# A change to a kernel

A Trainium2 kernel in Tile for eight cores. Each change is traced through the code before it is run; then its result is given, and at the end why.

## The inputs

From the reference program:

~~~python
D_MODEL = 2048
BATCH = 1
SEQ = 256
DEPTH = 1
CHUNK = 64
N_META = 16
EPS = 1e-6
D_SC = D_MODEL
SC_KERNEL = 3
MB_EXPAND = 2
D_INNER = MB_EXPAND * D_MODEL
MB_HEADDIM = 64
MB_HEADS = D_INNER // MB_HEADDIM
MB_GROUPS = 8
MB_STATE = 128
MB_CONV = 4
D_BC = MB_GROUPS * MB_STATE
D_XBC = D_INNER + 2 * D_BC
N_BRANCH = 2
D_FF = 5504
FFN_KERNEL = 3
IN_SIZES = (D_SC, D_SC, D_SC, D_INNER, D_XBC, MB_HEADS, N_BRANCH * D_MODEL)
D_IN_PROJ = 3 * D_SC + D_INNER + D_XBC + MB_HEADS + N_BRANCH * D_MODEL
kernel_name = "hybrid_shortconv_ssd_gated_block"
_drawn_inputs = setup_float32
def setup_float32(seed: int = 0) -> dict:
    key = jax.random.key(0)
    ks = jax.random.split(key, 24)
    f32 = jnp.float32
    nrm = lambda k, shape, s: jax.random.normal(k, shape, f32) * s
    x = nrm(ks[0], (BATCH, SEQ, D_MODEL), 1.0)
    meta_tokens = nrm(ks[1], (N_META, D_MODEL), 1.0)
    norm1_g = 1.0 + nrm(ks[2], (DEPTH, D_MODEL), 0.05)
    w_in = nrm(ks[3], (DEPTH, D_MODEL, D_IN_PROJ), D_MODEL ** -0.5)
    b_gate = nrm(ks[4], (DEPTH, N_BRANCH * D_MODEL), 0.1)
    sc_conv_w = nrm(ks[5], (DEPTH, SC_KERNEL, D_SC), SC_KERNEL ** -0.5)
    mb_conv_w = nrm(ks[6], (DEPTH, MB_CONV, D_XBC), MB_CONV ** -0.5)
    mb_conv_b = nrm(ks[7], (DEPTH, D_XBC), 0.01)
    dt0 = jnp.exp(jax.random.uniform(ks[8], (DEPTH, MB_HEADS), f32)
                  * (math.log(0.1) - math.log(0.001)) + math.log(0.001))
    dt_bias = dt0 + jnp.log(-jnp.expm1(-dt0))
    a_log = jnp.log(jax.random.uniform(ks[9], (DEPTH, MB_HEADS), f32, 1.0, 16.0))
    d_skip = 1.0 + nrm(ks[10], (DEPTH, MB_HEADS), 0.1)
    mb_norm_g = 1.0 + nrm(ks[11], (DEPTH, D_INNER), 0.05)
    w_a = nrm(ks[12], (DEPTH, D_SC, D_MODEL), D_SC ** -0.5)
    w_m = nrm(ks[13], (DEPTH, D_INNER, D_MODEL), D_INNER ** -0.5)
    w_o = nrm(ks[14], (DEPTH, D_MODEL, D_MODEL), D_MODEL ** -0.5)
    norm2_g = 1.0 + nrm(ks[15], (DEPTH, D_MODEL), 0.05)
    w_up = nrm(ks[16], (DEPTH, D_MODEL, 2 * D_FF), D_MODEL ** -0.5)
    ffn_conv_w = nrm(ks[17], (DEPTH, FFN_KERNEL, D_FF), FFN_KERNEL ** -0.5)
    ffn_conv_b = nrm(ks[18], (DEPTH, D_FF), 0.01)
    w_down = nrm(ks[19], (DEPTH, D_FF, D_MODEL), D_FF ** -0.5)
    normf_g = 1.0 + nrm(ks[20], (D_MODEL,), 0.05)
    return {"x": x, "meta_tokens": meta_tokens, "norm1_g": norm1_g, "w_in": w_in,
            "b_gate": b_gate, "sc_conv_w": sc_conv_w, "mb_conv_w": mb_conv_w,
            "mb_conv_b": mb_conv_b, "dt_bias": dt_bias, "a_log": a_log, "d_skip": d_skip,
            "mb_norm_g": mb_norm_g, "w_a": w_a, "w_m": w_m, "w_o": w_o, "norm2_g": norm2_g,
            "w_up": w_up, "ffn_conv_w": ffn_conv_w, "ffn_conv_b": ffn_conv_b,
            "w_down": w_down, "normf_g": normf_g}
def setup_float32(seed=0):
    import zlib
    import numpy as np
    out = dict(_drawn_inputs(seed))
    spreads = {}
    factors = {'mb_conv_b': 8.0, 'ffn_conv_b': 8.0}
    for name, (base, spread) in spreads.items():
        noise = np.random.default_rng([zlib.crc32(name.encode()), seed]).standard_normal(out[name].shape)
        drawn = base * np.exp(spread * noise) if base else spread * noise
        out[name] = __import__('jax').numpy.asarray(drawn.astype(out[name].dtype))
    for name, factor in factors.items():
        out[name] = (out[name] * factor).astype(out[name].dtype)
    return out
def setup_inputs():
    return {k: jnp.asarray(v).astype(jnp.bfloat16) for k, v in setup_float32(0).items()}
~~~

## The kernel

This version passes the check below. Parts that the changes do not touch are left out, as marked.

~~~python
from contextlib import ExitStack
import concourse.bass as bass
from concourse import mybir
from concourse.masks import make_identity
C8 = ("core_a", "core_b", "hbm")
BF = mybir.dt.bfloat16
F32 = mybir.dt.float32
I32 = mybir.dt.int32
AL = mybir.AluOpType
AF = mybir.ActivationFunctionType
GROUPS = [list(range(8))]
EPS = 1e-6
D = 2048
KT = 16
def input_shard_spec():
    return {
        "w_a": (None, None, C8),
        "w_m": (None, None, C8),
        "w_o": (None, C8, None),
        "w_down": (None, C8, None),
        "sc_conv_w": (None, None, C8),
        "ffn_conv_w": (None, None, C8),
# ... lines 23 to 28 left out
def kernel(tc, ins, outs):
    nc = tc.nc
    out = outs[0]
    V, S, P, T = nc.vector, nc.scalar, nc.gpsimd, nc.tensor
    es = ExitStack()
    with es:
        wp = es.enter_context(tc.sbuf_pool(name="wp", bufs=1))
        cp = es.enter_context(tc.sbuf_pool(name="cp", bufs=1))
        tp = es.enter_context(tc.sbuf_pool(name="tp", bufs=2))
        dp = es.enter_context(tc.tile_pool(name="dp", bufs=1, space=bass.MemoryType.DRAM))
        pp = es.enter_context(tc.psum_pool(name="pp", bufs=4))
        def acc():
            return pp.tile([128, 512], F32, name="acc", tag="acc", bufs=4)
        def tps(shape, dtype):
            return pp.tile(shape, dtype, name="tps", tag="tps", bufs=2)
        def tf(shape=(128, 288)):
            return tp.tile(list(shape), F32, name="tf", tag="tf", bufs=4)
        def tb(shape=(128, 288)):
            return tp.tile(list(shape), BF, name="tb", tag="tb", bufs=6)
        def yacc():
            return pp.tile([128, 512], F32, name="yps", tag="yps", bufs=2)
        def rsqrt(dst, x, t):
            V.tensor_scalar(dst.bitcast(I32), x.bitcast(I32), -0.5, 1597463007.0, AL.mult, AL.add)
            for _ in range(2):
                V.tensor_tensor(t, dst, dst, AL.mult)
                V.scalar_tensor_tensor(t, x, -0.5, t, AL.mult, AL.mult)
                V.scalar_tensor_tensor(dst, t, 1.5, dst, AL.add, AL.mult)
        def xchg(dst, src, stream, **kw):
            with tc.collective(replica_groups=GROUPS, shared_outs=[dst], sems=1, stream=stream) as cc:
                (recv,) = cc.sems
                inc = cc.remote_dma_broadcast_einops(dst, src, remote_sem=recv, **kw)
                cc.wait_inc(recv, inc, acquire=[dst])
        def bcast(dst, src, pat, stream):
            xchg(dst, src, stream, repeat=pat)
        def a2a(dst, src, pat, stream):
            xchg(dst, src, stream, rearrange=pat)
        def rsc(dst, src, stream, pat, **kw):
            with tc.collective(replica_groups=GROUPS, shared_outs=[dst], shared_ins=[src], sems=1, stream=stream) as cc:
                (recv,) = cc.sems
                inc = cc.remote_dma_broadcast_einops(dst, src, remote_sem=recv, reduce=pat, op=AL.add, **kw)
                cc.wait_inc(recv, inc, acquire=[dst], acquire_for_writing=[src])
        def kload(t, src, k0, k1, step):
            for q in range(k0, k1, step):
                nc.sync.dma_start(out=t[:, q:q + step, :], in_=src[:, q:q + step, :])
        def wtile(shape, name, off):
            return wp.tile(shape, BF, name=name, offset=off)
        EO = 93184
# ... lines 76 to 80 left out
        def xload(b):
            for h in range(2):
                nc.sync.dma_start(out=xt[:, b, h * 1024:(h + 1) * 1024],
                                  in_=ins["x"][0, b * 128:(b + 1) * 128, h * 1024:(h + 1) * 1024])
        xload(0)
        r1 = cp.tile([128, 128], BF, name="r1")
        r2 = cp.tile([128, 128], BF, name="r2")
        V.memset(r1[:], 0.0)
        g1r = cp.tile([16, 128], BF, name="g1r")
        S.dma_start(out=g1r[:], in_=ins["norm1_g"][0].rearrange("(k p) -> k p", p=128))
        ident = cp.tile([128, 128], BF, name="ident")
        make_identity(nc, ident[:])
        epst = cp.tile([128, 1], F32, name="epst")
        V.memset(epst[:], EPS)
        dum = cp.tile([128, 1], F32, name="dum")
        S.activation(dum[:], epst[:], AF.Sqrt)
        ones = cp.tile([128, 128], BF, name="ones")
# ... lines 98 to 110 left out
        d8 = cp.tile([8, 3], BF, name="d8")
# ... lines 112 to 118 left out
        def wload(name, off, n, col):
            t = wtile([128, 16, n], name, off)
            kload(t, wv[:, :, bass.ds(pid_s * n + col, n)], 0, 16, 4 if n == 256 else 8)
            return t
# ... lines 123 to 131 left out
        wc = wload("wc", 16384, 256, 2048)
        wh = wload("wh", 24576, 256, 4096)
        wb = wload("wb", 32768, 256, 0)
        wga = wload("wga", 68608, 256, 16448)
        wgm = wload("wgm", 76800, 256, 18496)
        ss = cp.tile([128, 24], F32, name="ss")
        rs = cp.tile([128, 4], F32, name="rs")
        xnT = wtile([128, 16, 272], "xnT", 136512)
        p1 = cp.tile([128, 58], F32, name="p1")
        V.memset(ss[:], 1.0)
        def sq_a(src, n, c, lo, hi):
            S.activation(sqa[0:n, lo:hi], src[:, lo:hi], AF.Square, accum_out=ss[0:n, c:c + 1])
        def sq_v(src, n, c, lo, hi):
            V.scalar_tensor_tensor(sqa[0:n, lo:hi], src[:, lo:hi], 1.0, src[:, lo:hi], AL.mult, AL.mult,
                                   accum_out=ss[0:n, c:c + 1])
        dgx = cp.tile([128, 2, 128], BF, name="dgx")
# ... lines 148 to 161 left out
        ET = mybir.EngineType
        d8f = cp.tile([8, 4], F32, name="d8f")
        def root_s(i, c):
            S.activation(rs[:, i:i + 1], ss[:, c + 4:c + 5], AF.Sqrt, bias=epst[:], scale=1.0 / D)
        def root_v(i):
            V.reciprocal(rs[:, i:i + 1], rs[:, i:i + 1])
        def xdiag(b):
            V.tensor_scalar(dgx[:, b, :], ident[:], rs[:, 2 * b:2 * b + 1], None, AL.mult)
        def dummies(n):
            for i in range(n):
                T.matmul(wdum[:, 0:128], ones[:], ones[:], start=True, stop=True)
        with tc.manual_schedule(engines={ET.PE, ET.Activation, ET.DVE}):
            sq_a(mt[:], 16, 8, 0, 1024)
            V.scalar_tensor_tensor(mq[:, 0:1024], mt[:, 1024:2048], 1.0, mt[:, 1024:2048], AL.mult, AL.mult,
                                   accum_out=ss[0:16, 9:10])
            pg1 = tps([128, 16], BF)
            T.transpose(pg1[:], g1r[:], ident[0:16, 0:16])
            V.tensor_copy(p1[:, 0:16], pg1[:])
            V.tensor_reduce(ss[:, 12:13], ss[:, 8:10], mybir.AxisListType.X, AL.add)
            sq_a(x0, 128, 0, 0, 576)
            sq_v(x0, 128, 1, 576, 1024)
# ... lines 183 to 186 left out
            dg = cp.tile([16, 16], BF, name="dg")
            V.tensor_scalar(dg[:], ident[0:16, 0:16], rs[0:16, 1:2], None, AL.mult)
            V.tensor_reduce(ss[:, 4:5], ss[:, 0:4], mybir.AxisListType.X, AL.add)
            dummies(22)
            pm = tps([128, 16, 16], F32)
            for k in range(16):
                T.matmul(pm[:, k, :], mt[:, k * 128:(k + 1) * 128], dg[:], start=True, stop=True)
            root_s(0, 0)
            root_v(0)
            dummies(4)
            xdiag(0)
            V.tensor_tensor(xnT[:, :, 0:16], pm[:], p1[:, 0:16].unsqueeze(2).to_broadcast([128, 16, 16]), AL.mult)
            xtrans(0)
            sq_a(x1, 128, 16, 0, 512)
            sq_v(x1, 128, 17, 512, 1024)
            sq_a(x1, 128, 18, 1024, 1536)
            sq_v(x1, 128, 19, 1536, 2048)
            V.tensor_reduce(ss[:, 20:21], ss[:, 16:20], mybir.AxisListType.X, AL.add)
            root_s(2, 16)
            root_v(2)
            xdiag(1)
            pxs = [acc() for _ in range(4)]
            def xs_part(lo, hi, k0, k1):
                for k in range(k0, k1):
                    for j in range(4):
                        T.matmul(pxs[j][:, lo:hi], wxs[:, k, j * 128:(j + 1) * 128], xnT[:, k, lo:hi],
                                 start=k == 0, stop=k == 15)
            xs_part(0, 144, 0, 11)
            xtrans(1)
            xs_part(0, 144, 11, 16)
            pdt = tps([128, 512], F32)
            for k in range(16):
                g = 32 * (k % 4)
                T.matmul(pdt[g:g + 8, 0:272], wdt[:, k, :], xnT[:, k, :], start=k < 4, stop=k >= 12,
                         tile_position=(0, g))
            pt = tps([128, 128], BF)
            T.transpose(pt[:], r1[:], ident[:])
            V.tensor_copy(p1[:, 16:46], pt[:, 0:30])
            V.tensor_copy(p1[:, 48:58], pt[:, 32:42])
            xs_part(144, 272, 0, 4)
            for j in range(4):
                for k in range(4, 16):
                    T.matmul(pxs[j][:, 144:272], wxs[:, k, j * 128:(j + 1) * 128], xnT[:, k, 144:272],
                             start=False, stop=k == 15)
            V.memset(d8f[:], 0.0)
            identf = cp.tile([8, 8], F32, name="identf")
            V.tensor_copy(identf[:], ident[0:8, 0:8])
            blk = cp.tile([128, 8, 16], F32, name="blk")
            sel8 = cp.tile([128, 8], BF, name="sel8")
            V.tensor_tensor(sel8[:], ident[:, 0:8], ident[:, 32:40], AL.add)
            V.tensor_tensor(sel8[:], sel8[:], ident[:, 64:72], AL.add)
            t16 = cp.tile([128, 16], F32, name="t16")
            V.tensor_reduce(t16[:], ident[:].rearrange("p (c i) -> p i c", i=16), mybir.AxisListType.X, AL.add)
            selc = cp.tile([128, 8, 128], BF, name="selc")
            P.memset(selc[:], 0.0)
# ... lines 242 to 245 left out
        spl = cp.tile([128, 272], BF, name="spl")
        P.memset(spl[:], 0.0)
        cmask = cp.tile([128, 272], BF, name="cmask")
        P.memset(cmask[:], 1.0)
        for o2, n in ((0, 128), (128, 128), (256, 16)):
            P.affine_select(out=cmask[:, o2:o2 + n], in_=cmask[:, o2:o2 + n], pattern=[[1, n]], compare_op=AL.is_ge, fill=0.0,
                            base=0, channel_multiplier=-1)
        sel = cp.tile([128, 8, 128], BF, name="sel")
        P.tensor_copy(sel[:], sel8[:].unsqueeze(2).to_broadcast([128, 8, 128]))
        xsT = cp.tile([128, 4, 272], BF, name="xsT")
        bct = cp.tile([128, 2, 272], BF, name="bct")
        def conv_silu(ps, dst, wi, wstep, bi):
            a = tf()
            S.activation(a[:, 0:272], ps, AF.Copy, scale=p1[:, wi + 3 * wstep:wi + 3 * wstep + 1])
            for k in (2, 1, 0):
                d = 3 - k
                V.scalar_tensor_tensor(a[:, d:272], ps[:, 0:272 - d], p1[:, wi + k * wstep:wi + k * wstep + 1], a[:, d:272],
                                       AL.mult, AL.add)
            S.activation(dst, a[:, 0:272], AF.Silu, bias=cbias[:, bi - 40:bi - 39])
        V.tensor_copy(d8f[:, 0:3], d8[:])
        S.activation(d8f[:, 3:4], d8f[:, 1:2], AF.Exp)
        dv = cp.tile([8, 272], F32, name="dv")
        du = cp.tile([8, 272], F32, name="du")
        dtT = cp.tile([8, 272], F32, name="dtT")
        acT = cp.tile([8, 272], F32, name="acT")
        one8 = cp.tile([8, 272], F32, name="one8")
        V.memset(one8[:], 1.0)
        V.tensor_scalar(dv[:], pdt[0:8, 0:272], d8f[:, 0:1], None, AL.add)
        for g in (32, 64, 96):
            V.tensor_tensor(dv[:], pdt[g:g + 8, 0:272], dv[:], AL.add)
        V.scalar_tensor_tensor(du[:], dv[:], -1.0, dv[:], AL.mult, AL.min)
        S.activation(du[:], du[:], AF.Exp)
        S.activation(du[:], du[:], AF.Ln, bias=1.0)
        cbias = cp.tile([128, 6], F32, name="cbias")
        S.activation(cbias[0:8, 0:6], du[:, 0:6], AF.Copy)
        S.activation(cbias[:], p1[:, 40:46], AF.Copy)
        V.scalar_tensor_tensor(dtT[:], dv[:], 0.0, du[:], AL.max, AL.add)
        V.tensor_scalar(dv[:], dtT[:], d8f[:, 3:4], -1.0, AL.mult, AL.mult)
        V.tensor_tensor_scan(acT[:], one8[:], dv[:], 0.0, AL.mult, AL.add)
        P.tensor_copy(spl[0:8, :], acT[:])
        P.tensor_tensor(du[:], acT[:], spl[0:8, :], AL.subtract)
        P.tensor_copy(spl[32:40, :], du[:])
        spm = cp.tile([8, 272], BF, name="spm")
# ... lines 289 to 291 left out
        P.tensor_copy(r2[0:1, 0:1], spl[64:65, 0:1])
        P.memset(r2[:], 0.0)
        P.dma_start(out=r2[0:16, :], in_=ins["norm2_g"][0].rearrange("(k p) -> k p", p=128))
        for i in range(2):
            P.dma_start(out=r2[16 + 2 * i:18 + 2 * i, :],
                        in_=ins["b_gate"][0, bass.ds(pid_g * 256 + 2048 * i, 256)].rearrange("(j p) -> j p", p=128))
        fw, fb = ins["ffn_conv_w"], ins["ffn_conv_b"]
        for k in range(3):
            P.dma_start(out=r2[24 + 6 * k:29 + 6 * k, :], in_=fw[0, k, 0:640].rearrange("(j p) -> j p", p=128))
            P.dma_start(out=r2[29 + 6 * k:30 + 6 * k, 0:48], in_=fw[0, k:k + 1, 640:688])
        P.dma_start(out=r2[42:47, :], in_=fb[0, 0:640].rearrange("(j p) -> j p", p=128))
        P.dma_start(out=r2[47:48, 0:48], in_=fb[0:1, 640:688])
        halo = dp.tile([8, 2, D], BF, name="halo")
        P.dma_start(out=halo[0], in_=ins["meta_tokens"][14:16, :])
        P.dma_start(out=halo[1:8], in_=ins["x"][0, 0:112, :].rearrange("(s i) d -> s i d", i=16)[:, 14:16, :])
        gfr = cp.tile([8, 256], BF, name="gfr")
        P.dma_start(out=gfr[:], in_=ins["normf_g"].rearrange("(c f) -> c f", c=8))
        gsel = cp.tile([8, 8, 16], BF, name="gsel")
        P.tensor_copy(gsel[:], ident[0:8, 0:8].unsqueeze(2).to_broadcast([8, 8, 16]))
        xrT = cp.tile([128, 2, 16, 18], BF, name="xrT")
        xrs = []
        for b in range(2):
            xr = wp.tile([18, D], BF, name="xr%d" % b, offset=119040 + 4608 * b)
            P.tensor_copy(xr[0:1, 0:1], spl[64:65, 0:1])
            if b == 0:
                P.dma_start(out=xr[0:2, :], in_=halo[bass.ds(pid_g, 1)].rearrange("o i d -> (o i) d"))
                P.dma_start(out=xr[2:18, :], in_=ins["x"][0, bass.ds(pid_g * 16, 16), :])
            else:
                P.dma_start(out=xr[:], in_=ins["x"][0, bass.ds(pid_g * 16 + 126, 18), :])
            xrs.append(xr)
        for j in range(4):
            conv_silu(pxs[j][:, 0:272], xsT[:, j, :], 16 + j, 4, 40 + j)
        def proj(w, c0, lo, hi=272, ps=None):
            ps = ps or acc()
            for k in range(16):
                T.matmul(ps[:, 0:hi - lo], w[:, k, c0:c0 + 128], xnT[:, k, lo:hi], start=k == 0, stop=k == 15)
            return ps
        def xdt_prep():
            xdt = cp.tile([128, 3, 512], BF, name="xdt")
            for c in range(3):
                n = 128 if c < 2 else 16
                pn = tps([128, 512], BF)
                for j in range(4):
                    T.transpose(pn[0:n, j * 128:(j + 1) * 128], xsT[:, j, c * 128:c * 128 + n], ident[:])
                V.tensor_tensor(xdt[0:n, c, :].rearrange("p (h q) -> p h q", q=64),
                                pn[0:n, :].rearrange("p (h q) -> p h q", q=64),
                                dts[c][0:n].unsqueeze(2).to_broadcast([n, 8, 64]), AL.mult)
            return xdt
        def prep():
            r8 = cp.tile([8, 64], F32, name="r8")
            V.memset(r8[:], 1.0)
            V.tensor_scalar(r8[:], r8[:], d8f[:, 2:3], None, AL.mult)
            pd8 = tps([64, 8], F32)
            T.transpose(pd8[:], r8[:], identf[:])
            dsk = cp.tile([128, 4], F32, name="dsk")
            for i in range(2):
                V.tensor_copy(dsk[64 * i:64 * i + 64, :], pd8[:].rearrange("p (j t) -> p t j", t=2)[:, i, :])
            sc = cp.tile([128, 6, 8], F32, name="sc")
            V.memset(sc[:], 0.0)
            pst = tps([128, 6, 8], F32)
            for i, src in enumerate((dtT, acT)):
                for c in range(2):
                    T.transpose(pst[:, 2 * i + c, :], src[:, c * 128:(c + 1) * 128], identf[:])
            pst2 = tps([16, 2, 8], F32)
            for i, src in enumerate((dtT, acT)):
                T.transpose(pst2[:, i, :], src[:, 256:272], identf[:])
            V.tensor_copy(sc[:, 0:4, :], pst[:, 0:4, :])
            V.tensor_copy(sc[0:16, 4:6, :], pst2[:])
            dts = [sc[:, 0, :], sc[:, 1, :], sc[:, 4, :]]
            nac = cp.tile([128, 6, 8], F32, name="nac")
            V.tensor_scalar(nac[:], sc[:], -1.0, None, AL.mult)
            nacs = [nac[:, 2, :], nac[:, 3, :], nac[:, 5, :]]
            return dts, nacs, dsk
        zz = cp.tile([128, 4, 258], BF, name="zz")
        with tc.manual_schedule(engines={ET.PE}):
            for i, w in enumerate((wB, wC)):
                ps = proj(w, 0, 0, ps=yacc())
                conv_silu(ps[:, 0:272], bct[:, i, :], 32 + 4 * i, 1, 44 + i)
                for j in range(2):
                    pz = proj(wz[i], j * 128, 14)
                    S.activation(zz[:, 2 * i + j, :], pz[:, 0:258], AF.Silu)
                    if (i, j) == (1, 0):
                        xdt = xdt_prep()
                if i == 0:
                    dts, nacs, dsk = prep()
        cbm = cp.tile([128, 432], BF, name="cbm")
        V.memset(cbm[:, 256:272], 0.0)
        pcb = tps([128, 512], F32)
        BT, CT = bct[:, 0, :], bct[:, 1, :]
        for c, (o2, n) in enumerate(((0, 128), (128, 128), (256, 16))):
            T.matmul(pcb[0:n, o2:o2 + n], BT[:, o2:o2 + n], CT[:, o2:o2 + n], start=True, stop=True)
        T.matmul(pcb[:, 272:416], BT[:, 0:128], CT[:, 128:272], start=True, stop=True)
        T.matmul(pcb[:, 416:432], BT[:, 128:256], CT[:, 256:272], start=True, stop=True)
        V.tensor_tensor(cbm[:, 0:256], pcb[:, 0:256], cmask[:, 0:256], AL.mult)
        V.tensor_tensor(cbm[0:16, 256:272], pcb[0:16, 256:272], cmask[0:16, 256:272], AL.mult)
        V.tensor_copy(cbm[:, 272:432], pcb[:, 272:432])
        y2 = cp.tile([128, 4, 258], BF, name="y2")
        yps, mms = {}, {}
        CH = ((0, 0, 128), (128, 128, 128), (256, 256, 16))
        YM = ((0, 0, 0, 128), (0, 272, 128, 144), (1, 128, 128, 128), (1, 416, 256, 16), (2, 256, 256, 16))
        for h in range(8):
            j, o = h // 2, 64 * (h % 2)
            if h % 2 == 0:
                yps[j] = yacc()
            yp = yps[j]
            pa = tps([128, 512], F32)
            ee = tp.tile([128, 432], BF, name="ee", bufs=3)
            sg = tp.tile([128, 272], F32, name="sg", bufs=3)
            T.matmul(pa[:, 0:272], sel[0:96, h, :], spl[0:96, :], start=True, stop=True)
            for c, (o2, t0, n) in enumerate(CH):
                V.tensor_scalar(sg[:, o2:o2 + n], pa[:, t0:t0 + n], nacs[c][:, h:h + 1], 0.0, AL.add, AL.min)
            S.activation(ee[:, 272:416], pa[:, 128:272], AF.Exp, bias=nacs[0][:, h:h + 1])
            S.activation(ee[:, 416:432], pa[:, 256:272], AF.Exp, bias=nacs[1][:, h:h + 1])
            S.activation(ee[:, 0:272], sg[:], AF.Exp)
            mm = tp.tile([128, 432], BF, name="mm", bufs=4)
            V.tensor_tensor(mm[:], ee[:], cbm[:], AL.mult)
            mms[h] = mm
            if h % 2 == 1:
                for i, (c, o2, t0, n) in enumerate(YM):
                    ns = 128 if c < 2 else 16
                    for g in (h - 1, h):
                        q = 64 * (g % 2)
                        T.matmul(yp[q:q + 64, t0:t0 + n], xdt[0:ns, c, 64 * g:64 * g + 64], mms[g][0:ns, o2:o2 + n],
                                 start=i < 2, stop=i in (0, 4))
                V.scalar_tensor_tensor(y2[:, j, :], xsT[:, j, 14:272], dsk[:, j:j + 1], yp[:, 14:272], AL.mult, AL.add)
        pss = acc()
        for j in range(4):
            V.tensor_tensor(y2[:, j, :], y2[:, j, :], zz[:, j, :], AL.mult)
            sq = tb()
            S.activation(sq[:, 0:258], y2[:, j, :], AF.Square)
            T.matmul(pss[:, 0:258], ones[:], sq[:, 0:258], start=j == 0, stop=j == 3)
        HV = ((0, 130), (130, 128))
        ym = [cp.tile([128, 4, HV[b][1]], BF, name="ym%d" % b) for b in range(2)]
        ymR = [wtile([128, 8, 4, HV[b][1]], "ymR%d" % b, EO + 8320 * b) for b in range(2)]
        ry = tf()
        S.activation(ry[:, 0:258], pss[:, 0:258], AF.Sqrt, bias=epst[:], scale=1.0 / 512.0)
        V.reciprocal(ry[:, 0:258], ry[:, 0:258])
        for b, (lo, n) in enumerate(HV):
            s = slice(lo, lo + n)
            for j in range(4):
                V.scalar_tensor_tensor(ym[b][:, j, :], y2[:, j, s], p1[:, 54 + j:55 + j], ry[:, s], AL.mult, AL.mult)
            bcast(ymR[b][:], ym[b][:], "R p a f -> S p R a f", "m%d" % b)
        ya = cp.tile([128, 2, 258], BF, name="ya")
        for j in range(2):
            pc = proj(wc, j * 128, 12)
            csb = tb()
            S.activation(csb[:, 0:260], pc[:, 0:260], AF.Copy)
            ph = proj(wh, j * 128, 12)
            u = tb()
            V.tensor_tensor(u[:, 0:260], ph[:, 0:260], csb[:, 0:260], AL.mult)
            cv = tf()
            V.tensor_scalar(cv[:, 0:258], u[:, 2:260], p1[:, 52 + j:53 + j], None, AL.mult)
            V.scalar_tensor_tensor(cv[:, 0:258], u[:, 1:259], p1[:, 50 + j:51 + j], cv[:, 0:258], AL.mult, AL.add)
            V.scalar_tensor_tensor(cv[:, 0:258], u[:, 0:258], p1[:, 48 + j:49 + j], cv[:, 0:258], AL.mult, AL.add)
            pb = proj(wb, j * 128, 14)
            V.tensor_tensor(ya[:, j, :], pb[:, 0:258], cv[:, 0:258], AL.mult)
        yaA = wtile([128, 8, 2, 258], "yaA", 128256)
        bcast(yaA[:], ya[:], "R p a f -> S p R a f", "a")
        wa = wtile([128, 16, 256], "wa", 44032)
        kload(wa, ins["w_a"][0].rearrange("(k p) c -> p k c", p=128), 0, 16, 4)
        wm = wtile([128, 32, 256], "wm", 52224)
        kload(wm, ins["w_m"][0].rearrange("(k p) c -> p k c", p=128), 0, 32, 4)
        wo = wtile([128, 2, D], "wo", 84992)
        for h in range(2):
            kload(wo[:, :, h * 1024:(h + 1) * 1024], ins["w_o"][0].rearrange("(k p) c -> p k c", p=128)[:, :, h * 1024:(h + 1) * 1024], 0, 2, 1)
        p2 = cp.tile([128, 48], F32, name="p2")
        pt2 = tps([128, 128], BF)
        T.transpose(pt2[:], r2[:], ident[:])
        V.tensor_copy(p2[:, 0:16], pt2[:, 0:16])
        V.tensor_copy(p2[:, 20:48], pt2[:, 20:48])
        V.tensor_scalar(p2[:, 16:20], pt2[:, 16:20], 0.5, None, AL.mult)
        wup = []
        wuv = ins["w_up"][0].rearrange("(k p) c -> p k c", p=128)
        def wup_load(q, dep):
            t = wtile([128, 4, 1376], "wup%d" % q, 11008 * q)
            for h in range(2):
                for i in range(2):
                    if dep is not None and (q > 0 or h == 1):
                        V.tensor_copy(t[0:1, 2 * h, 688 * i:688 * i + 1], dep)
                    nc.sync.dma_start(out=t[:, 2 * h:2 * h + 2, 688 * i:688 * i + 688],
                                      in_=wuv[:, 4 * q + 2 * h:4 * q + 2 * h + 2, bass.ds(pid_s * 688 + 5504 * i, 688)])
            wup.append(t)
        wup_load(0, ym[1][0:1, 0, 0:1])
        wup_load(1, ym[1][0:1, 0, 0:1])
        for b in range(2):
            pr = tps([128, 16, 18], BF)
            for k in range(16):
                T.transpose(pr[:, k, :], xrs[b][:, k * 128:(k + 1) * 128], ident[0:18, 0:18])
            S.activation(xrT[:, b], pr[:], AF.Copy)
        tg = cp.tile([128, 4, 258], BF, name="tg")
        t1 = cp.tile([128, 2, 258], F32, name="t1")
        mix = cp.tile([128, 2, 258], BF, name="mix")
        recv1 = [wtile([128, 8, 288] if b == 0 else [128, 288], "recv1%d" % b, 109824 + 4608 * b) for b in range(2)]
        part = [wtile([128, 8, 16, 18], "part%d" % b, 119040 + 4608 * b) for b in range(2)]
        every = [wtile([128, 8, 16, 18], "every%d" % b, (136512, 128256)[b]) for b in range(2)]
        wd = wtile([128, 6, D], "wd", 44032)
        def wd_load(b, dep):
            for m in range(3 * b, 3 * b + 3):
                n = 128 if m < 5 else 48
                V.tensor_copy(wd[0:1, m, 0:1], dep)
                if m < 5:
                    nc.sync.dma_start(out=wd[:, m, :], in_=ins["w_down"][0, 128 * m:128 * m + n, :])
                else:
                    V.tensor_copy(wd[64:65, m, 0:1], dep)
                    for i in range(2):
                        nc.sync.dma_start(
                            out=wd[64 * i:64 * i + n, m, :].rearrange("p (c t f) -> p c t f", t=2, f=512)[:, :, i, :],
                            in_=ins["w_down"][0, 640:688, :].rearrange("p (c t f) -> p c t f", t=2, f=512)[:, :, i, :])
        hres = cp.tile([128, 2, 256], BF, name="hres")
        gf = cp.tile([128, 256], BF, name="gf")
        pgf = tps([128, 256], F32)
        T.matmul(pgf[:], gsel[:].rearrange("p c i -> p (c i)"), gfr[:], start=True, stop=True)
        S.activation(gf[:], pgf[:], AF.Copy)
        def norm2(b):
            hft = tf()
            hf = hft[:].rearrange("p (d t) -> p d t", t=18)
            if b == 0:
                pr = yacc()
                for r in range(8):
                    T.matmul(pr[:, 0:288], ident[:], recv1[b][:, r, :], start=r == 0, stop=r == 7)
                pr = pr[:, 0:288]
            else:
                pr = recv1[b][:]
            V.tensor_tensor(hf, pr.rearrange("p (d t) -> p d t", t=18), xrT[:, b], AL.add)
            sq = tb()
            S.activation(sq[:], hft[:], AF.Square)
            hb = tb()
            V.tensor_copy(hb[:, 0:256].rearrange("p (j c i) -> p c j i", j=2, c=8),
                          hf.rearrange("p (c j) t -> p c j t", j=2)[:, :, :, 2:18])
            yield
            p18 = tps([128, 18], F32)
            for k in range(16):
                T.matmul(p18[:], ones[:], sq[:, 18 * k:18 * k + 18], start=k == 0, stop=k == 15)
            hgt = tf()
            hg = hgt[:].rearrange("p (d t) -> p d t", t=18)
            V.tensor_tensor(hg, hf, p2[:, 0:16].unsqueeze(2).to_broadcast([128, 16, 18]), AL.mult)
            n18 = tp.tile([128, 3, 18], F32, name="n18")
            V.tensor_scalar(n18[:, 0, :], p18[:], 1.0 / D, EPS, AL.mult, AL.add)
            if b == 0:
                S.activation(n18[:, 1, :], n18[:, 0, :], AF.Sqrt)
                V.reciprocal(n18[:, 1, :], n18[:, 1, :])
            else:
                rsqrt(n18[:, 1, :], n18[:, 0, :], n18[:, 2, :])
            xn2 = tb()
            x3 = xn2[:].rearrange("p (d t) -> p d t", t=18)
            V.tensor_tensor(x3, hg, n18[:, 1, :].unsqueeze(1).to_broadcast([128, 16, 18]), AL.mult)
            bcast(every[b][:], x3, "R p d t -> S p R d t", "e%d" % b)
            if b == 0:
                wup_load(3, x3[0:1, 0, 0:1])
            yield
            pz = tps([128, 256], BF)
            for j in range(2):
                T.transpose(pz[:, j * 128:(j + 1) * 128], hb[:, j * 128:(j + 1) * 128], ident[:])
            S.activation(hres[:, b, :], pz[:], AF.Copy)
            yield
        def gate(b, q):
            lo, n = HV[b]
            pg = proj((wga, wgm)[q // 2], (q % 2) * 128, 14 + lo, 14 + lo + n, yacc() if (b, q) == (1, 0) else None)
            S.activation(tg[:, q, lo:lo + n], pg[:, 0:n], AF.Tanh, bias=p2[:, 16 + q:17 + q], scale=0.5)
        n2 = [norm2(0), norm2(1)]
        with tc.manual_schedule(engines={ET.PE}):
            for q in range(4):
                gate(0, q)
            for b, (lo, n) in enumerate(HV):
                s = slice(lo, lo + n)
                if b == 1:
                    for q in range(1, 4):
                        gate(1, q)
                    S.activation(dum[:], tg[:, 3, 257:258], AF.Sqrt, bias=epst[:], scale=0.0)
                    next(n2[0])
                for j in range(2):
                    pa = acc()
                    for k in range(16):
                        T.matmul(pa[:, 0:n], wa[:, k, j * 128:(j + 1) * 128], yaA[:, k // 2, k % 2, s], start=k == 0, stop=k == 15)
                    V.scalar_tensor_tensor(t1[:, j, s], tg[:, j, s], 1.0, pa[:, 0:n], AL.add, AL.mult)
                if b == 1:
                    next(n2[0])
                for j in range(2):
                    pm_ = acc()
                    for k in range(32):
                        T.matmul(pm_[:, 0:n], wm[:, k, j * 128:(j + 1) * 128], ymR[b][:, k // 4, k % 4, :], start=k == 0, stop=k == 31)
                    tm = tf()
                    V.scalar_tensor_tensor(tm[:, 0:n], tg[:, 2 + j, s], 1.0, pm_[:, 0:n], AL.add, AL.mult)
                    V.tensor_tensor(mix[:, j, s], tm[:, 0:n], t1[:, j, s], AL.add)
                if b == 0:
                    gate(1, 0)
                else:
                    next(n2[0])
                GR = [(d0, min(3, 16 - d0)) for d0 in range(0, 16, 3)]
                phs = [acc() if gi < 4 else yacc() for gi in range(6)]
                def wom(gi, d, j):
                    o = 130 * (d - GR[gi][0])
                    T.matmul(phs[gi][:, o:o + 130], wo[:, j, d * 128:(d + 1) * 128], mix[:, j, 128 * b:128 * b + 130],
                             start=j == 0, stop=j == 1)
                for gi, (d0, nd) in enumerate(GR):
                    wom(gi, d0, 0)
                for gi, (d0, nd) in enumerate(GR):
                    wom(gi, d0, 1)
                    for d in range(d0 + 1, d0 + nd):
                        wom(gi, d, 0)
                        wom(gi, d, 1)
                for gi, (d0, nd) in enumerate(GR):
                    ph_ = phs[gi]
                    a0 = ph_[:, 0:130]
                    src = bass.AP(a0.tensor, a0.offset, [a0.ap[0], (16, 8), (130, nd), (1, 18)])
                    if gi % 2 == 0:
                        V.tensor_scalar(part[b][:, :, d0:d0 + nd, :], src, 0.5, None, AL.mult)
                    else:
                        S.activation(part[b][:, :, d0:d0 + nd, :], src, AF.Copy, scale=0.5)
                if b == 0:
                    wup_load(2, part[0][0:1, 0, 15, 0:1])
                if b == 0:
                    a2a(recv1[b][:], part[b][:].rearrange("p s d t -> p s (d t)"), "R p S f -> S p R f", "r%d" % b)
                else:
                    rsc(recv1[b][:], part[b][:].rearrange("p s d t -> p s (d t)"), "r%d" % b, "R p S f -> S p f")
        fin = [wtile([128, D], "fin%d" % b, EO + 4096 * b) for b in range(2)]
        recvF = [wtile([128, 8, 256] if b else [128, 256], "recvF%d" % b, EO + 8192 + 4096 * b) for b in range(2)]
        gath = [wtile([128, D], "gath%d" % b, 119040 + 4096 * b) for b in range(2)]
        act = [tp.tile([128, 6, 128], BF, name="act") for b in range(2)]
        cyc = [0]
        def facc():
            cyc[0] += 1
            return yacc() if cyc[0] % 3 == 0 else acc()
        def up(b, ms):
            for m in ms:
# ... lines 617 to 622 left out
                def mu(k):
                    T.matmul(puv, wup[k // 4][:, k % 4, m * 128:m * 128 + n], every[b][:, :, k, :], start=k == 0, stop=k == 15)
                def mv(k):
                    T.matmul(pvv, wup[k // 4][:, k % 4, 688 + m * 128:688 + m * 128 + n],
                             every[b][:, :, k, 2:18], start=k == 0, stop=k == 15)
# ... lines 628 to 650 left out
                if m == 5:
                    V.tensor_copy(act[b][64:64 + n, m, :], act[b][0:n, m, :])
        def dm(pf, b, c, m, start, stop, lo=0, hi=512):
            o, n = (64 * (c % 2), 48) if m == 5 else (0, 128)
            T.matmul(pf[:, 0:hi - lo], act[b][o:o + n, m, :], wd[o:o + n, m, c * 512 + lo:c * 512 + hi], start=start, stop=stop)
        def fx(b, c0, c1):
            lo, hi = 512 * c0, 512 * c1
            if b == 0:
                q = c0 // 2
                rsc(recvF[0][64 * q:64 * q + 64], fin[0][:, lo:hi], "f%d%d" % (b, c0),
                    "R (S i) (c f) -> S (c i) f", sizes={"i": 16, "f": 256})
            else:
                xchg(recvF[1][:, 2 * c0:2 * c1, :], fin[1][:, lo:hi], "f%d%d" % (b, c0),
                     rearrange="R (S i) (c f) -> S (R i) c f", sizes={"i": 16, "f": 256})
# ... lines 665 to 690 left out
        def final(b):
# ... lines 692 to 704 left out
            fss = tp.tile([128, 4], F32, name="fss")
# ... lines 706 to 725 left out
        with tc.manual_schedule(engines={ET.PE}):
# ... lines 727 to 745 left out
~~~

## The check

Each version is built for the chip and then run in the instruction-level simulator with its race detector on. The run must end, and the outputs must be finite and agree with the reference within bounds. A version can fail by a data race, a semaphore race, a deadlock, NaN or inf, wrong values, a read of memory that it has not written, or a refusal by the build. The simulator fills memory that was never written with NaN and refuses most reads of bytes that still belong to an earlier tile. Tile gives a tile its slot at its first write; tiles of one tag take their slots in the order in which the code first writes them, while other ready work may be reordered; a deadlock over slots is found when the kernel is built. The race detector takes semaphore waits and drains, with what follows from them, as order. Queue order serves between TensorE's matmuls and transposes, except in the row-tile case below; on another engine it does not order a compute instruction's write after an earlier compute instruction's read, whatever the distance. It also counts as data races, when nothing orders them, two engines on one PSUM bank and 32-partition quadrant, reads included; two matmuls from different row tiles of one tiling mode into one bank and quadrant; and two Pool instructions in which different Q7 cores both read or both write the same 16 partitions, the cores being counted from each operand's start partition. A wait on an engine's compute instruction covers its earlier compute instructions. Most reads of SBUF or PSUM bytes last written under another tensor's name are refused, padding included.

## Change 1, to the kernel above

~~~diff
--- before.py
+++ after.py
@@ -328,35 +328,33 @@
             return ps
         def xdt_prep():
             xdt = cp.tile([128, 3, 512], BF, name="xdt")
+            pn01, pn2 = tps([128, 2, 512], BF), tps([128, 512], BF)
             for c in range(3):
                 n = 128 if c < 2 else 16
-                pn = tps([128, 512], BF)
+                pn = pn01[:, c, :] if c < 2 else pn2[0:16]
                 for j in range(4):
-                    T.transpose(pn[0:n, j * 128:(j + 1) * 128], xsT[:, j, c * 128:c * 128 + n], ident[:])
-                V.tensor_tensor(xdt[0:n, c, :].rearrange("p (h q) -> p h q", q=64),
-                                pn[0:n, :].rearrange("p (h q) -> p h q", q=64),
+                    T.transpose(pn[:, j * 128:(j + 1) * 128], xsT[:, j, c * 128:c * 128 + n], ident[:])
+                V.tensor_tensor(xdt[0:n, c, :].rearrange("p (h q) -> p h q", q=64), pn.rearrange("p (h q) -> p h q", q=64),
                                 dts[c][0:n].unsqueeze(2).to_broadcast([n, 8, 64]), AL.mult)
             return xdt
         def prep():
             r8 = cp.tile([8, 64], F32, name="r8")
             V.memset(r8[:], 1.0)
             V.tensor_scalar(r8[:], r8[:], d8f[:, 2:3], None, AL.mult)
-            pd8 = tps([64, 8], F32)
-            T.transpose(pd8[:], r8[:], identf[:])
+            pst = tps([128, 64], F32)
+            pd8 = pst[0:64, 48:56]
+            T.transpose(pd8, r8[:], identf[:])
             dsk = cp.tile([128, 4], F32, name="dsk")
             for i in range(2):
-                V.tensor_copy(dsk[64 * i:64 * i + 64, :], pd8[:].rearrange("p (j t) -> p t j", t=2)[:, i, :])
+                V.tensor_copy(dsk[64 * i:64 * i + 64, :], pd8.rearrange("p (j t) -> p t j", t=2)[:, i, :])
             sc = cp.tile([128, 6, 8], F32, name="sc")
             V.memset(sc[:], 0.0)
-            pst = tps([128, 6, 8], F32)
             for i, src in enumerate((dtT, acT)):
                 for c in range(2):
-                    T.transpose(pst[:, 2 * i + c, :], src[:, c * 128:(c + 1) * 128], identf[:])
-            pst2 = tps([16, 2, 8], F32)
-            for i, src in enumerate((dtT, acT)):
-                T.transpose(pst2[:, i, :], src[:, 256:272], identf[:])
-            V.tensor_copy(sc[:, 0:4, :], pst[:, 0:4, :])
-            V.tensor_copy(sc[0:16, 4:6, :], pst2[:])
+                    T.transpose(pst[:, 8 * (2 * i + c):8 * (2 * i + c) + 8], src[:, c * 128:(c + 1) * 128], identf[:])
+                T.transpose(pst[0:16, 32 + 8 * i:40 + 8 * i], src[:, 256:272], identf[:])
+            V.tensor_copy(sc[:, 0:4, :], pst[:, 0:32].rearrange("p (c h) -> p c h", h=8))
+            V.tensor_copy(sc[0:16, 4:6, :], pst[0:16, 32:48].rearrange("p (c h) -> p c h", h=8))
             dts = [sc[:, 0, :], sc[:, 1, :], sc[:, 4, :]]
             nac = cp.tile([128, 6, 8], F32, name="nac")
             V.tensor_scalar(nac[:], sc[:], -1.0, None, AL.mult)
@@ -374,26 +372,38 @@
                         xdt = xdt_prep()
                 if i == 0:
                     dts, nacs, dsk = prep()
+        ya = cp.tile([128, 2, 258], BF, name="ya")
+        def projg(w, c0, lo):
+            ps = acc()
+            for k in range(16):
+                T.matmul(ps[:, 0:272 - lo], w[:, k, c0:c0 + 128], xnT[:, k, lo:272], start=k == 0, stop=k == 15)
+                yield
+            return ps
+        def sconv():
+            for j in range(2):
+                pc = yield from projg(wc, j * 128, 12)
+                csb = tb()
+                S.activation(csb[:, 0:260], pc[:, 0:260], AF.Copy)
+                ph = yield from projg(wh, j * 128, 12)
+                u = tb()
+                V.tensor_tensor(u[:, 0:260], ph[:, 0:260], csb[:, 0:260], AL.mult)
+                cv = tf()
+                S.activation(cv[:, 0:258], u[:, 2:260], AF.Copy, scale=p1[:, 52 + j:53 + j])
+                V.scalar_tensor_tensor(cv[:, 0:258], u[:, 1:259], p1[:, 50 + j:51 + j], cv[:, 0:258], AL.mult, AL.add)
+                V.scalar_tensor_tensor(cv[:, 0:258], u[:, 0:258], p1[:, 48 + j:49 + j], cv[:, 0:258], AL.mult, AL.add)
+                pb = yield from projg(wb, j * 128, 14)
+                V.tensor_tensor(ya[:, j, :], pb[:, 0:258], cv[:, 0:258], AL.mult)
+        scg = sconv()
+        def fill(n):
+            for _ in range(n):
+                next(scg, None)
         cbm = cp.tile([128, 432], BF, name="cbm")
         V.memset(cbm[:, 256:272], 0.0)
-        pcb = tps([128, 512], F32)
-        BT, CT = bct[:, 0, :], bct[:, 1, :]
-        for c, (o2, n) in enumerate(((0, 128), (128, 128), (256, 16))):
-            T.matmul(pcb[0:n, o2:o2 + n], BT[:, o2:o2 + n], CT[:, o2:o2 + n], start=True, stop=True)
-        T.matmul(pcb[:, 272:416], BT[:, 0:128], CT[:, 128:272], start=True, stop=True)
-        T.matmul(pcb[:, 416:432], BT[:, 128:256], CT[:, 256:272], start=True, stop=True)
-        V.tensor_tensor(cbm[:, 0:256], pcb[:, 0:256], cmask[:, 0:256], AL.mult)
-        V.tensor_tensor(cbm[0:16, 256:272], pcb[0:16, 256:272], cmask[0:16, 256:272], AL.mult)
-        V.tensor_copy(cbm[:, 272:432], pcb[:, 272:432])
         y2 = cp.tile([128, 4, 258], BF, name="y2")
-        yps, mms = {}, {}
+        mms = {}
         CH = ((0, 0, 128), (128, 128, 128), (256, 256, 16))
         YM = ((0, 0, 0, 128), (0, 272, 128, 144), (1, 128, 128, 128), (1, 416, 256, 16), (2, 256, 256, 16))
-        for h in range(8):
-            j, o = h // 2, 64 * (h % 2)
-            if h % 2 == 0:
-                yps[j] = yacc()
-            yp = yps[j]
+        def head(h):
             pa = tps([128, 512], F32)
             ee = tp.tile([128, 432], BF, name="ee", bufs=3)
             sg = tp.tile([128, 272], F32, name="sg", bufs=3)
@@ -406,45 +416,58 @@
             mm = tp.tile([128, 432], BF, name="mm", bufs=4)
             V.tensor_tensor(mm[:], ee[:], cbm[:], AL.mult)
             mms[h] = mm
-            if h % 2 == 1:
-                for i, (c, o2, t0, n) in enumerate(YM):
-                    ns = 128 if c < 2 else 16
-                    for g in (h - 1, h):
-                        q = 64 * (g % 2)
-                        T.matmul(yp[q:q + 64, t0:t0 + n], xdt[0:ns, c, 64 * g:64 * g + 64], mms[g][0:ns, o2:o2 + n],
-                                 start=i < 2, stop=i in (0, 4))
-                V.scalar_tensor_tensor(y2[:, j, :], xsT[:, j, 14:272], dsk[:, j:j + 1], yp[:, 14:272], AL.mult, AL.add)
-        pss = acc()
-        for j in range(4):
+        sqs = {}
+        def pair(j):
+            yp = yacc()
+            for i, (c, o2, t0, n) in enumerate(YM):
+                ns = 128 if c < 2 else 16
+                for g in (2 * j, 2 * j + 1):
+                    q = 64 * (g % 2)
+                    T.matmul(yp[q:q + 64, t0:t0 + n], xdt[0:ns, c, 64 * g:64 * g + 64], mms[g][0:ns, o2:o2 + n],
+                             start=i < 2, stop=i in (0, 4))
+            V.scalar_tensor_tensor(y2[:, j, :], xsT[:, j, 14:272], dsk[:, j:j + 1], yp[:, 14:272], AL.mult, AL.add)
             V.tensor_tensor(y2[:, j, :], y2[:, j, :], zz[:, j, :], AL.mult)
-            sq = tb()
-            S.activation(sq[:, 0:258], y2[:, j, :], AF.Square)
-            T.matmul(pss[:, 0:258], ones[:], sq[:, 0:258], start=j == 0, stop=j == 3)
+            sqs[j] = tb()
+            S.activation(sqs[j][:, 0:258], y2[:, j, :], AF.Square)
         HV = ((0, 130), (130, 128))
         ym = [cp.tile([128, 4, HV[b][1]], BF, name="ym%d" % b) for b in range(2)]
         ymR = [wtile([128, 8, 4, HV[b][1]], "ymR%d" % b, EO + 8320 * b) for b in range(2)]
-        ry = tf()
-        S.activation(ry[:, 0:258], pss[:, 0:258], AF.Sqrt, bias=epst[:], scale=1.0 / 512.0)
-        V.reciprocal(ry[:, 0:258], ry[:, 0:258])
-        for b, (lo, n) in enumerate(HV):
-            s = slice(lo, lo + n)
+        def gnorm():
+            pss = yacc()
             for j in range(4):
-                V.scalar_tensor_tensor(ym[b][:, j, :], y2[:, j, s], p1[:, 54 + j:55 + j], ry[:, s], AL.mult, AL.mult)
-            bcast(ymR[b][:], ym[b][:], "R p a f -> S p R a f", "m%d" % b)
-        ya = cp.tile([128, 2, 258], BF, name="ya")
-        for j in range(2):
-            pc = proj(wc, j * 128, 12)
-            csb = tb()
-            S.activation(csb[:, 0:260], pc[:, 0:260], AF.Copy)
-            ph = proj(wh, j * 128, 12)
-            u = tb()
-            V.tensor_tensor(u[:, 0:260], ph[:, 0:260], csb[:, 0:260], AL.mult)
-            cv = tf()
-            V.tensor_scalar(cv[:, 0:258], u[:, 2:260], p1[:, 52 + j:53 + j], None, AL.mult)
-            V.scalar_tensor_tensor(cv[:, 0:258], u[:, 1:259], p1[:, 50 + j:51 + j], cv[:, 0:258], AL.mult, AL.add)
-            V.scalar_tensor_tensor(cv[:, 0:258], u[:, 0:258], p1[:, 48 + j:49 + j], cv[:, 0:258], AL.mult, AL.add)
-            pb = proj(wb, j * 128, 14)
-            V.tensor_tensor(ya[:, j, :], pb[:, 0:258], cv[:, 0:258], AL.mult)
+                T.matmul(pss[:, 0:258], ones[:], sqs[j][:, 0:258], start=j == 0, stop=j == 3)
+            ry = tf()
+            S.activation(ry[:, 0:258], pss[:, 0:258], AF.Sqrt, bias=epst[:], scale=1.0 / 512.0)
+            V.reciprocal(ry[:, 0:258], ry[:, 0:258])
+            for b, (lo, n) in enumerate(HV):
+                s = slice(lo, lo + n)
+                for j in range(4):
+                    V.scalar_tensor_tensor(ym[b][:, j, :], y2[:, j, s], p1[:, 54 + j:55 + j], ry[:, s], AL.mult, AL.mult)
+                bcast(ymR[b][:], ym[b][:], "R p a f -> S p R a f", "m%d" % b)
+        with tc.manual_schedule(engines={ET.PE}):
+            fill(8)
+            pcb = tps([128, 512], F32)
+            BT, CT = bct[:, 0, :], bct[:, 1, :]
+            for c, (o2, n) in enumerate(((0, 128), (128, 128), (256, 16))):
+                T.matmul(pcb[0:n, o2:o2 + n], BT[:, o2:o2 + n], CT[:, o2:o2 + n], start=True, stop=True)
+            T.matmul(pcb[:, 272:416], BT[:, 0:128], CT[:, 128:272], start=True, stop=True)
+            T.matmul(pcb[:, 416:432], BT[:, 128:256], CT[:, 256:272], start=True, stop=True)
+            V.tensor_tensor(cbm[:, 0:256], pcb[:, 0:256], cmask[:, 0:256], AL.mult)
+            V.tensor_tensor(cbm[0:16, 256:272], pcb[0:16, 256:272], cmask[0:16, 256:272], AL.mult)
+            V.tensor_copy(cbm[:, 272:432], pcb[:, 272:432])
+            head(0)
+            fill(4)
+            head(1)
+            for h in range(2, 8):
+                fill(9)
+                head(h)
+                if h % 2 == 1:
+                    pair(h // 2 - 1)
+            fill(18)
+            pair(3)
+            fill(10)
+            gnorm()
+            fill(100)
         yaA = wtile([128, 8, 2, 258], "yaA", 128256)
         bcast(yaA[:], ya[:], "R p a f -> S p R a f", "a")
         wa = wtile([128, 16, 256], "wa", 44032)
~~~

### Trace

1. Hunks in order.
 - `xdt_prep`: three `tps` tiles become two, `pn01` [128,2,512] BF and `pn2` [128,512] BF.
 - `prep`: `pd8`, `pst`, `pst2` become slices of one `pst` [128,64] F32.
 - `ya`, `projg`, `sconv`, `fill`: the short-conv branch becomes a generator; its first tap moves to `S.activation` with Copy.
 - The head loop becomes `head(h)`, `pair(j)`, `gnorm()`. `pss` moves from tag `acc` to `yps`, and four `sqs` tiles of `tb` stay live.
 - A PE manual schedule interleaves `fill`, the `pcb` matmuls, heads and pairs.

2. `pn01` bytes: 2*512*2 = 2048 per partition, exactly one bank. c=0 takes bytes 0-1023, c=1 bytes 1024-2047. `pn = pn01[:, c, :]` is [128,512]. `pn2[0:16]` is [16,512], and `xsT[:, j, 256:272]` transposes to [16,128], so the shapes match. Every run is 128 even bf16 elements, so the paired 2-byte slots land at their own addresses.

3. Can c=1's transposes meet V's read of c=0 in one bank? The four c=1 transposes and the `V.tensor_tensor` of c=0 belong to the same tile. Tile serializes any same-bank pair of two engines within a tensor, so PE waits for V. The transposes may clear written bits over the bank. The Trainium skill's PSUM page says bits are cleared, not data, and nothing accumulates here, so c=0's data stands whichever order the tracker fixes. V needs `dts`, which `prep()` made in trip i=0, before `xdt_prep` at (1,0). No cycle.

4. `pst` columns: i=0 writes 0:8 and 8:16, then 32:40 on partitions 0-15. i=1 writes 16:24 and 24:32, then 40:48. `pd8` is 48:56 on partitions 0-63. Reads are [:,0:32], [0:16,32:48] and [0:64,48:56], all written; 56:64 is never read. `rearrange("p (c h) -> p c h", h=8)` gives [128,4,8] and [16,2,8], matching `sc[:, 0:4]` and `sc[0:16, 4:6]`. Column 8*(2i+c) lands on sc index 2i+c, as in the old layout.

5. Do mixed output heights (64, 128, 16) in that bank cross row tiles? All inputs are [8,n] starting at partition 0, so the row position is 0 throughout and only the column extent differs. Queue order serves on PE. The `dsk` copies read the bank between transposes, and the same-tile tracker covers them.

6. Generator counts. Each `projg` yields 16 times, and an evacuation runs on the following `next`. Evacuations fall on calls 17 (`csb` j=0), 33 (`u`, `cv`), 49 (`ya` j=0), 65, 81 and 97. Fills sum 8+4+6*9 = 66, +18 = 84, +10 = 94, then `fill(100)` ends it at call 97 and the default absorbs the rest. Both `ya` halves are therefore written before `bcast(yaA[:], ya[:], ...)`. `lo` is 12 for wc and wh (260 columns) and 14 for wb (258), as before.

7. `S.activation(cv[:, 0:258], u[:, 2:260], AF.Copy, scale=p1[...])`: `conv_silu` uses the same form with a per-partition scale, and the ScalarE page allows scale as a [128,1] pointer. SBUF bf16 in, fp32 out, is legal. Tap 52+j still multiplies columns 2:260.

8. PSUM slots: acc 4 + tps 2 + yps 2 = 8 banks, unchanged. `acc`: the four `pz`, then pc, ph, pb for each j, each freed by one S or V read that waits on no later matmul. `yps`: the two `proj(..., ps=yacc())`, four `yp`, then `pss`. `pss` takes the slot of pair(2), freed by its `y2` op. The groups left open across a head are `acc` tiles with banks of their own, so the `start=True` of `pa`, `pcb` or `yp` cannot clear their bits.

9. `tps` in the second block: `pcb`, pa0, pa1, ... pa1 needs `pcb` released by the three V ops that make `cbm`; these need only `pcb` and `cmask`. pa2 needs pa0's `sg` and `ee` reads. ee has 3 buffers: ee3 needs mm0 written, which needs `cbm`. Nothing there waits on later PE work.

10. Does `mm` with bufs=4 jam now that pairs lag? After head(3), mm0..mm3 are live. `pair(0)` stands on PE right after head(3)'s `sel` matmul and reads mm0 and mm1 only. mm4 is first written after head(4), so its slot comes from a pair already queued. Middle: head(5) holds mm2..mm5, then `pair(1)` frees two. Last: head(7) holds mm4..mm7, `pair(2)` then `pair(3)` drain them. Four buffers suffice.

11. `tb` with bufs=6, in code order: csb0 (17), sqs0 (pair 0, after 30), u0 (33), sqs1 (after 48), csb1 (65), sqs2 (after 66), u1 (81), sqs3 (after 84). u1 is the seventh and csb0 is free once u0 is written. sqs3 is the eighth: if slots come from a free pool, u0's serves, freed by `cv` at call 33. Suppose instead a strict ring: it would wait for sqs0, whose reader is gnorm's j=0 matmul. That matmul sits behind `pair(3)` and `fill(10)` (calls 85-94, no evacuation) and does not need sqs3; only j=3 does. The cycle does not form under either rule.

12. `tf` with bufs=4: cv0, cv1 (81), ry (94). cv1 waits for pb at 97, after gnorm's PE work, while ry needs only `pss`. At most two are live. In `gnorm`, `pss` accumulates j=0 to 3 without interruption, start at 0 and stop at 3.

13. `pair(j)` keeps the old flags. i=1's start clears bits over columns 0:128 as well, but no later matmul adds there; i=2 and i=4 add onto columns that i=1 wrote, and i=3 and i=4 share 256:272. `head(h)` runs to `mms[h] = mm`, and `cbm` is written earlier in code than any head reads it.

14. Fixed-offset tiles: `wup1` covers 11008-22016, over wc (16384-24576). Its first write copies from `ym[1]`, made in gnorm; wc's last matmul is call 64, before gnorm on PE. `wup0` ends at 11008. `wup2` waits for `part[0]`. `yaA` at 128256 and `ymR` at `EO` are created and broadcast in the same order m0, m1, a. Collectives inside a PE-only manual block occur already with `a2a`. No new SBUF tile is added; `ya` only moves.

15. Python scope: `fill`, `head`, `pair` and `gnorm` use names bound before the block runs (`xdt`, `nacs`, `dsk`, `zz`, `ymR`). `proj` remains for `gate`. The left-out lines (xtrans, down, final, the shard spec) are not touched.

16. Weighing: no step led to a failure. The riskiest new access is sqs3's `tb` slot beside the lagging `mm` tiles; it closes because `T.matmul(pss[:, 0:258], ones[:], sqs[j][:, 0:258], ...)` for j=0 waits on nothing sqs3 makes, and because `pair(h // 2 - 1)` precedes the next head. Next is the shared bank of `pn01` and `pst`, covered by same-bank serialization. The forecast is a pass, with a slot deadlock as the residual risk.

Verdict before the run: it passes the check (chance of passing: 88 in 100).

### Result

The version passed the check.

## Why change 1 passed

A near version read memory that it had not written, or went out of bounds:

~~~text
concourse.bass_interp.WorkerFailure: Worker process crashed during simulation: 1 (exit code 1), 2 (exit code 1), 3 (exit code 1), 4 (exit code 1), 5 (exit code 1), 6 (exit code 1), 7 (exit code 1), 8 (exit code 1)
Worker 1 raised RuntimeError: Attempt to read data for sbuf tensor cbm_784 (id: 71) accessed memory that's partially uninitialized
(The other workers' errors are in this exception's `raised`, and on stderr.)
~~~

From that version to this one:

~~~diff
--- before.py
+++ after.py
@@ -447,6 +447,4 @@
         with tc.manual_schedule(engines={ET.PE}):
             fill(8)
-            head(0)
-            fill(4)
             pcb = tps([128, 512], F32)
             BT, CT = bct[:, 0, :], bct[:, 1, :]
@@ -458,4 +456,5 @@
             V.tensor_tensor(cbm[0:16, 256:272], pcb[0:16, 256:272], cmask[0:16, 256:272], AL.mult)
             V.tensor_copy(cbm[:, 272:432], pcb[:, 272:432])
+            head(0)
             fill(4)
             head(1)
~~~

The change moves the writers of `cbm`, all but the memset, into the manual block and puts the reader into `head(h)`: `V.tensor_tensor(mm[:], ee[:], cbm[:], AL.mult)` reads all 432 columns. Before the block, only `V.memset(cbm[:, 256:272], 0.0)` has written `cbm`, which is 16 columns. Three V operations that evacuate `pcb` write the rest: two fill the other columns, and one rewrites 256:272 on 16 partitions.

In this version the block runs `fill(8)`, the `pcb` matmuls, the two masked products and `V.tensor_copy(cbm[:, 272:432], pcb[:, 272:432])`, and only then `head(0)`. Those writes cover columns 0:256, 256:272 on 16 partitions, and 272:432. With the memset every byte that the product reads has a writer earlier in the code.

The near version called `head(0)` before `pcb = tps(...)`. Tile takes dependencies in the order the code makes the accesses, so the first product had only the memset to wait for; the later writes came after it as writes behind a read. The message names `cbm_784` as "partially uninitialized", which fits 16 of 432 columns written. It does not name the reading instruction, but the `mm` product of `head(0)` is the only read of `cbm` that the near version places before those writes. The rule, that a read of unwritten bytes is refused, comes from the check. What the near version would give on a chip is not run.

The trace in hindsight. The forecast was right. Step 13 decided it with "`cbm` is written earlier in code than any head reads it", and step 9 rests on the same order when it names the three V operations that make `cbm`. Recounted: the fills sum to 66, 84 and 94; evacuations fall on calls 17, 33, 49, 65, 81 and 97; `u1` and `sqs3` are the seventh and eighth `tb` tiles. Step 16 named the slot of `sqs3` as the riskiest access, whereas the near version broke on the first read of `cbm`. The pass settles, for the build and the simulator, the doubts on the `tb`, `mm` and `tps` slots and on the shared bank of `pn01` and `pst`.

To carry over. When straight-line code is turned into helpers called in an interleaved order, check for each tile a helper reads in full, such as `cbm`, that every column is written in code before the first call, and do not count a small memset as covering it.
